# A change to a kernel

A Trainium2 kernel in Tile for eight cores. Each change is traced through the code before it is run; then its result is given, and at the end why.

## The inputs

From the reference program:

~~~python
D_MODEL = 1024
BATCH = 1
SEQ = 512
DEPTH = 1
DEC_BATCH = 1
DEC_SEQ = 256
PAST_LEN = 128
N_HEADS = 8
QK_NOPE = 64
QK_ROPE = 32
V_HEAD = 64
Q_LORA = 384
KV_LORA = 256
ATTN_WIDTH = N_HEADS * V_HEAD
ROPE_THETA = 10000.0
Q_BLOCK = 128
ATTN_SCALE = (QK_NOPE + QK_ROPE) ** -0.5
CONV_CH = D_MODEL - ATTN_WIDTH
CONV_K = 31
CONV_PAD = (CONV_K - 1) // 2
IN_WIDTH = Q_LORA + KV_LORA + QK_ROPE + 2 * CONV_CH
MIX_WIDTH = ATTN_WIDTH + CONV_CH
D_FF = -(-8 * D_MODEL // (3 * 256)) * 256
EPS = 1e-6
kernel_name = "hymba_mla_conformer_encoder"
_first_inputs = setup_float32
_narrow_inputs = setup_float32
~~~

The reference program's inputs, by name, type and shape, before any split over the cores:

~~~text
x_prompt: bfloat16 [1, 512, 1024]
x_sample: bfloat16 [1, 256, 1024]
norm1_g: bfloat16 [1, 1024]
w_in: bfloat16 [1, 1024, 1696]
q_norm_g: bfloat16 [1, 384]
w_uq: bfloat16 [1, 384, 768]
kv_norm_g: bfloat16 [1, 256]
w_ukv: bfloat16 [1, 256, 1024]
dw_w: bfloat16 [1, 31, 512]
dw_b: bfloat16 [1, 512]
conv_ln_g: bfloat16 [1, 512]
conv_ln_b: bfloat16 [1, 512]
attn_out_g: bfloat16 [1, 512]
conv_out_g: bfloat16 [1, 512]
w_out: bfloat16 [1, 1024, 1024]
norm2_g: bfloat16 [1, 1024]
w_gate: bfloat16 [1, 1024, 2816]
w_up: bfloat16 [1, 1024, 2816]
w_down: bfloat16 [1, 2816, 1024]
final_g: bfloat16 [1024]
~~~

## The kernel

This version passes the check below.

~~~python
import numpy as np
import concourse.bass as bass
import concourse.tile as tile
from concourse import mybir
from concourse.libnrt import PhysicalAddress, get_dma_mask_from_physical, logical_to_physical_core_id
BF = mybir.dt.bfloat16
FH = mybir.dt.float16
F32 = mybir.dt.float32
ALU = mybir.AluOpType
AF = mybir.ActivationFunctionType
AX = mybir.AxisListType
ET = mybir.EngineType
G8 = [list(range(8))]
ALL = ("core_a", "core_b", "hbm")
D = 1024
EPS = 1e-6
SCALE = float(96 ** -0.5)
TA, TB = 64, 32
NT = TA + TB
TG = 32
NFF = 11
def input_shard_spec():
    return {
        "x_prompt": (None, ALL, None),
        "x_sample": (None, ALL, None),
        "w_uq": (None, None, ALL),
        "w_ukv": (None, None, ALL),
        "dw_w": (None, None, ALL),
        "dw_b": (None, ALL),
        "w_gate": (None, None, "hbm"),
        "w_up": (None, None, "hbm"),
        "w_down": (None, "hbm", None),
    }
def _route(arm, to_rank):
    lg = arm.logical - arm.logical % 8 + to_rank
    ph = logical_to_physical_core_id(lg, arm.node_id_4, trn_type="TRN2")
    pa = PhysicalAddress.from_phys(ph, node_id=arm.node_id_4)
    mask = get_dma_mask_from_physical(int(arm) % 128, ph)
    return dict(pid=pa.pnc, routing_id=pa.rid), mask
def _first_bits(mask, n):
    bits = [i for i in range(16) if mask >> i & 1][:n]
    assert len(bits) == n
    return sum(1 << b for b in bits)
def _tables():
    inv = (1.0 / (np.float32(10000.0) ** (np.arange(0, 32, 2, dtype=np.float32) / np.float32(32)))).astype(np.float32)
    ang = np.arange(512, dtype=np.float32)[:, None] * inv[None, :]
    cos, sin = np.cos(ang).astype(np.float32), np.sin(ang).astype(np.float32)
    c2 = np.concatenate([cos, cos], 1)
    s2 = np.concatenate([-sin, sin], 1)
    q = np.ones((128, 512), np.float32)
    q[64:96], q[96:128] = c2.T, s2.T
    q *= np.float32(SCALE)
    k = np.zeros((8, NT, 64), np.float32)
    for r in range(8):
        k[r, :TA, :32], k[r, :TA, 32:] = c2[64 * r:64 * r + 64], s2[64 * r:64 * r + 64]
        k[r, TA:, :32], k[r, TA:, 32:] = c2[32 * r:32 * r + 32], s2[32 * r:32 * r + 32]
    return q.astype(np.float16), k
def kernel(tc, ins, outs):
    nc = tc.nc
    V, S, P, T = nc.vector, nc.scalar, nc.gpsimd, nc.tensor
    pid = nc.sync.partition_id()
    qtab_np, ktab_np = _tables()
    qtab_d = nc.inline_tensor(qtab_np, name="qtab_d")
    ktab_d = nc.inline_tensor(ktab_np.reshape(8 * NT, 64), name="ktab_d")
    SYNC = mybir.DependencyInfo(mybir.DependencyClass.Sync, mybir.DependencyReason.DATA)
    w_in = ins["w_in"][0]
    with tc.sbuf_pool(name="const", bufs=1) as cp, \
         tc.sbuf_pool(name="work", bufs=2) as wp, \
         tc.psum_pool(name="ps", bufs=1) as pp, \
         tc.manual_schedule(engines={ET.PE, ET.DVE, ET.Activation, ET.SP}):
        turn = [0]
        def ps(name, cols=512, dt=F32, bank=None):
            if bank is None:
                bank, turn[0] = turn[0], (turn[0] + 1) % 8
            return pp.tile([128, cols], dt, name=name, tag=f"b{bank}")
        xs = cp.tile([NT, D], BF, name="xs")
        nc.sync.dma_start(out=xs[0:TA], in_=ins["x_prompt"][0])
        nc.scalar.dma_start(out=xs[TA:NT], in_=ins["x_sample"][0])
        wA = cp.tile([128, 8, 672], BF, name="wA")
        wc = cp.tile([128, 8, 128], BF, name="wc")
        w_in_v = w_in.rearrange("(p k) n -> p k n", k=8)
        g1 = cp.tile([128, 8], BF, name="g1")
        nc.scalar.dma_start(out=g1[:], in_=ins["norm1_g"][0].rearrange("(p k) -> p k", k=8))
        def ld(out, in_):
            return nc.sync.dma_start(out=out, in_=in_)
        gqkv = cp.tile([128, 6], BF, name="gqkv")
        V.memset(gqkv[:], 1.0)
        ktab = cp.tile([NT, 64], F32, name="ktab")
        wuq = cp.tile([128, 3, 96], BF, name="wuq")
        wukv = cp.tile([128, 2, 128], BF, name="wukv")
        dwl = cp.tile([16, 128], BF, name="dwl")
        V.memset(dwl[:], 0.0)
        dww = ins["dw_w"][0]
        for c in range(4):
            ld(wA[:, 2 * c:2 * c + 2, :], w_in_v[:, 2 * c:2 * c + 2, 0:672])
            if c == 1:
                ld(gqkv[:, 0:2], ins["kv_norm_g"][0].rearrange("(p k) -> p k", k=2))
            if c == 2:
                ld(gqkv[:, 3:6], ins["q_norm_g"][0].rearrange("(p k) -> p k", k=3))
        ld(ktab[:], ktab_d[bass.ds(pid * NT, NT), :])
        ld(dwl[0:16, 0:64], dww[0:31:2, :])
        ld(dwl[0:15, 64:128], dww[1:31:2, :])
        ld(wuq[:], ins["w_uq"][0].rearrange("(p k) n -> p k n", k=3))
        ld(wukv[:], ins["w_ukv"][0].rearrange("(p k) n -> p k n", k=2))
        for c in range(2):
            ld(wc[:, :, 64 * c:64 * c + 64], w_in_v[:, :, bass.ds(pid * 64 + (672 + 512 * c), 64)])
        qtab = cp.tile([128, 512], FH, name="qtab")
        ld(qtab[:], qtab_d[:, :])
        lng = cp.tile([128, 4, 4], BF, name="lng")
        for i, n in enumerate(("conv_ln_g", "conv_ln_b", "conv_out_g", "attn_out_g")):
            ld(lng[:, i, :], ins[n][0].rearrange("(p k) -> p k", k=4))
        dwb = cp.tile([128, 64], BF, name="dwb")
        ld(dwb[:], ins["dw_b"][0:1, :].to_broadcast([128, 64]))
        g2 = cp.tile([128, 8], BF, name="g2")
        ld(g2[:], ins["norm2_g"][0].rearrange("(k p) -> p k", k=8))
        xg = cp.tile([128, 3, 256], BF, name="xg")
        for g in range(3):
            src = (ins["x_sample"][0], ins["x_prompt"][0][0:32], ins["x_prompt"][0][32:64])[g]
            ld(xg[:, g, :], src.rearrange("t (h n) -> h t n", h=4))
        actw = cp.tile([128, 4], F32, name="actw")
        V.memset(actw[:], 0.0)
        S.activation(actw[:], actw[:], AF.Exp)
        zz = cp.tile([128, 512], BF, name="zz")
        V.memset(zz[:], 0.0)
        ident = cp.tile([128, 128], BF, name="ident")
        P.memset(ident[:], 0.0)
        P.affine_select(out=ident[:], in_=ident[:], compare_op=ALU.not_equal, fill=1.0, base=0,
                        pattern=[[-1, 128]], channel_multiplier=1)
        negh = cp.tile([128, 4], F32, name="negh")
        V.memset(negh[:], -0.5)
        onesb = cp.tile([128, 1], BF, name="onesb")
        V.memset(onesb[:], 1.0)
        idenh = cp.tile([128, 128], FH, name="idenh")
        V.tensor_copy(idenh[:], ident[:])
        U = cp.tile([128, 544 + 288], BF, name="U")
        P.memset(U[:], 0.0)
        vaug = cp.tile([128, 6, 65], BF, name="vaug")
        P.memset(vaug[:], 1.0)
        krr = cp.tile([NT, 128], FH, name="krr")
        P.memset(krr[:], 0.0)
        def warm(n):
            pw = ps("pw")
            for i in range(n):
                T.matmul(pw[:, 0:512], lhsT=zz[:, 0:128], rhs=zz[:], start=True, stop=True)
        warm(14)
        def rsq(dst, src, scale, n, eps=EPS):
            t = wp.tile([128, 4], F32, name="rsq_t", tag="rsq_t", bufs=4)
            p = dst.shape[0]
            V.tensor_scalar(t[:p, :n], src, scale, eps, op0=ALU.mult, op1=ALU.add)
            return P.tensor_tensor(dst, t[:p, :n], negh[:p, :n], op=ALU.pow)
        junk = cp.tile([128, D], BF, name="junk")
        ssx = cp.tile([NT, 1], F32, name="ssx")
        S.activation(junk[:NT, :], xs[:], AF.Square, accum_out=ssx[:])
        r1 = cp.tile([NT, 1], F32, name="r1")
        rsq(r1[:], ssx[:], 1.0 / D, 1)
        h1 = cp.tile([NT, D], FH, name="h1")
        V.tensor_scalar(h1[:], xs[:], r1[:], None, op0=ALU.mult)
        xT = cp.tile([128, 8, NT], FH, name="xT")
        for h in range(2):
            pt = ps("pt", 1024, FH)
            for k in range(4):
                T.transpose(pt[:, k * NT:(k + 1) * NT], h1[:, bass.ds(4 * h + k, 128, step=8)], idenh[:NT, :NT])
            xT_i = V.tensor_tensor(xT[:, 4 * h:4 * h + 4, :], pt[:, 0:4 * NT].rearrange("p (k t) -> p k t", k=4),
                            g1[:, 4 * h:4 * h + 4].unsqueeze(2).to_broadcast([128, 4, NT]), op=ALU.mult)
        fold = cp.tile([128, 4, 32], F32, name="fold")
        fold1 = cp.tile([128, 32], F32, name="fold1")
        V.tensor_reduce(fold1[:], ident[:].rearrange("p (h t) -> p t h", h=4), axis=AX.X, op=ALU.add)
        V.tensor_copy(fold[:], fold1[:].unsqueeze(1).to_broadcast([128, 4, 32]))
        fold = fold[:].rearrange("p h t -> p (h t)")
        sel = cp.tile([64, 2, 4, 32], F32, name="sel")
        for g in range(2):
            V.tensor_copy(sel[:, g], ident[0:64, 32 * g:32 * g + 32].unsqueeze(1).to_broadcast([64, 4, 32]))
        xall = cp.tile([128, 8, 8, NT], FH, name="xall", tag="big")
        with tc.collective(replica_groups=G8, shared_outs=[xall[:]], sems=1, stream="xg") as cc:
            n1 = cc.remote_dma_broadcast_einops(xall[:], xT[:], remote_sem=cc.sems[0], repeat="R p c t -> S p R c t")
            cc.wait_inc(cc.sems[0], n1, acquire=[xall[:]])
        warm(2)
        pcq = ps("pcq")
        pkv = ps("pkv")
        for k in range(8):
            T.matmul(pkv[:NT, 0:288], lhsT=xT[:, k, :], rhs=wA[:, k, 384:672], start=k == 0, stop=k == 7)
            T.matmul(pcq[:NT, 0:384], lhsT=xT[:, k, :], rhs=wA[:, k, 0:384], start=k == 0, stop=k == 7)
        warm(4)
        pdw = ps("pdw", 1024, BF)
        T.transpose(pdw[:, 0:16], dwl[:], ident[0:16, 0:16])
        warm(2)
        ssq = cp.tile([NT, 2], F32, name="ssq")
        S.activation(junk[:NT, 0:256], pkv[:NT, 0:256], AF.Square, scale=1.0 / 16.0, accum_out=ssq[:, 1:2])
        S.activation(junk[:NT, 256:640], pcq[:NT, 0:384], AF.Square, scale=float(384 ** -0.5), accum_out=ssq[:, 0:1])
        ka = cp.tile([NT, 32], F32, name="ka")
        kb = cp.tile([NT, 32], F32, name="kb")
        V.tensor_tensor(ka[:], pkv[:NT, 256:288], ktab[:, 0:32], op=ALU.mult)
        V.tensor_tensor(kb[:, 0:16], pkv[:NT, 272:288], ktab[:, 32:48], op=ALU.mult)
        V.tensor_tensor(kb[:, 16:32], pkv[:NT, 256:272], ktab[:, 48:64], op=ALU.mult)
        V.tensor_tensor(krr[:, 64:96], ka[:], kb[:], op=ALU.add)
        V.tensor_tensor(krr[:, 96:128], ka[:], kb[:], op=ALU.add)
        scl = cp.tile([NT, 2], F32, name="scl")
        scl_i = rsq(scl[:], ssq[:], 1.0, 2)
        cqs = cp.tile([NT, 384], FH, name="cqs")
        ckvs = cp.tile([NT, 256], FH, name="ckvs")
        V.tensor_scalar(ckvs[:], pkv[:NT, 0:256], scl[:, 1:2], None, op0=ALU.mult)
        S.activation(cqs[:], pcq[:NT, 0:384], AF.Copy, scale=scl[:, 0:1])
        plt = ps("plt", 1024, FH)
        for c in range(2):
            T.transpose(plt[:, c * NT:(c + 1) * NT], ckvs[:, bass.ds(c, 128, step=2)], idenh[:NT, :NT])
        T.transpose(plt[:, 2 * NT:3 * NT], krr[:], idenh[:NT, :NT])
        for c in range(3):
            T.transpose(plt[:, (3 + c) * NT:(4 + c) * NT], cqs[:, bass.ds(c, 128, step=3)], idenh[:NT, :NT])
        warm(4)
        pl6 = plt[:, 0:6 * NT].rearrange("p (k t) -> p k t", k=6)
        mB = cp.tile([128, 6, TB], FH, name="mB")
        mA = cp.tile([128, 6, TA], FH, name="mA")
        V.tensor_tensor(mB[:], pl6[:, :, TA:NT], gqkv[:].unsqueeze(2).to_broadcast([128, 6, TB]), op=ALU.mult)
        mA_i = V.tensor_tensor(mA[:], pl6[:, :, 0:TA], gqkv[:].unsqueeze(2).to_broadcast([128, 6, TA]), op=ALU.mult)
        wq2 = cp.tile([128, 3, 128], BF, name="wq2")
        S.copy(wq2[:, :, 0:96], wuq[:])
        S.copy(wq2[:, :, 96:112], wuq[:, :, 80:96])
        S.copy(wq2[:, :, 112:128], wuq[:, :, 64:80])
        mask = cp.tile([128, 64], F32, name="mask")
        V.tensor_tensor(mask[:], ident[:, 0:64], ident[:, 64:128], op=ALU.add)
        wcol = cp.tile([128, 16], F32, name="wcol")
        V.tensor_scalar(wcol[:], pdw[:, 0:16], 0.5, None, op0=ALU.mult)
        dg = cp.tile([128, 16, 64], BF, name="dg")
        P.tensor_tensor(dg[:], mask[:].unsqueeze(1).to_broadcast([128, 16, 64]), wcol[:].unsqueeze(2).to_broadcast([128, 16, 64]), op=ALU.mult)
        aB = cp.tile([128, 8, 6, TB], FH, name="aB")
        aA = cp.tile([128, 8, 6, TA], FH, name="aA")
        with tc.collective(replica_groups=G8, shared_outs=[aB[:], aA[:]], sems=2, stream="ag") as cc:
            n1 = cc.remote_dma_broadcast_einops(aB[:], mB[:], remote_sem=cc.sems[0], repeat="R p c t -> S p R c t")
            n2 = cc.remote_dma_broadcast_einops(aA[:], mA[:], remote_sem=cc.sems[1], repeat="R p c t -> S p R c t")
            cc.wait_inc(cc.sems[0], n1, acquire=[aB[:]])
            cc.wait_inc(cc.sems[1], n2, acquire=[aA[:]])
        chain = [mA_i.ins.name] * 4
        def late(out, in_):
            d = nc.sync.dma_start(out=out, in_=in_)
            tc.add_manual_dep(d.ins, chain[-4], SYNC, reason="throttle")
            chain.append(d.ins.name)
        wout = cp.tile([128, 8, D], BF, name="wout")
        w_out = ins["w_out"][0]
        for half in (1, 0):
            v = w_out[512 * half:512 * half + 512].rearrange("(p k) n -> p k n", k=4)
            for j in range(4):
                late(wout[:, 4 * half + j:4 * half + j + 1, :], v[:, j:j + 1, :])
        wg = cp.tile([128, 8, NFF * 128], BF, name="wg")
        wu = cp.tile([128, 8, NFF * 128], BF, name="wu")
        wd = cp.tile([128, NFF, D], BF, name="wd")
        gv = ins["w_gate"][0].rearrange("(k p) n -> p k n", k=8)
        uv = ins["w_up"][0].rearrange("(k p) n -> p k n", k=8)
        dv = ins["w_down"][0].rearrange("(i p) n -> p i n", p=128)
        for lo, hi in ((0, 384), (384, 768), (768, 1152), (1152, 1408)):
            for w, v in ((wg, gv), (wu, uv)):
                for k in (0, 4):
                    late(w[:, k:k + 4, lo:hi], v[:, k:k + 4, lo:hi])
        for i in range(NFF):
            late(wd[:, i:i + 1], dv[:, i:i + 1])
        fg = cp.tile([128, 256], BF, name="fg")
        for h in range(4):
            late(fg[h * 32:(h + 1) * 32], ins["final_g"][None, h * 256:(h + 1) * 256].to_broadcast([32, 256]))
        OPS, BANK = {}, {}
        def op(name, eng, dur, deps, fn, lat=0.0, alloc=None, rd=()):
            assert name not in OPS and all(d in OPS for d in deps), name
            OPS[name] = (eng, dur, tuple(deps), fn, lat, alloc, tuple(rd) + ((alloc,) if alloc else ()))
        def ext(name, at):
            op(name, None, at, (), None)
        def dve(n):
            return 0.07 + n * 1.04e-3
        def act(n):
            return 0.14 + n * 0.83e-3
        for name, at in (("xall", 23.2), ("dg", 24.6), ("agB", 25.6), ("agA", 27.8), ("woC", 32.5), ("woA", 35.7),
                         ("w0", 40.5), ("w1", 45.4), ("w2", 50.2), ("w3", 53.6), ("wd", 62.5)):
            ext(name, at)
        SQ = "BA"
        SEQ = ((0, 256, aB, TB, 2), (256, 512, aA, TA, 4))
        GROUPS = ((0,), (1, 2))
        def rsq_op(name, deps, dst, src, scale, n, rd=()):
            op(name, "D", 0.07, deps, lambda: rsq(dst(), src(), scale, n), lat=0.7 + 0.15 * n, rd=rd)
        th = cp.tile([64, 768], F32, name="th")
        ybs = [cp.tile([128, 2, 64], BF, name="ybB"), cp.tile([128, 4, 64], BF, name="ybA")]
        yts = [cp.tile([TB, 8, 64], BF, name="ytB"), cp.tile([TA, 8, 64], BF, name="ytA")]
        kT = cp.tile([128, 768], FH, name="kT")
        qT = cp.tile([128, 768], FH, name="qT")
        ob = cp.tile([128, 6, 64], BF, name="ob")
        ats = [cp.tile([TB, 8, 64], BF, name="atB"), cp.tile([TA, 8, 64], BF, name="atA")]
        lnf = cp.tile([128, 2, 4], F32, name="lnf")
        cog = cp.tile([128, 4], F32, name="cog")
        def lnprep():
            V.tensor_copy(lnf[:], lng[:, 0:2, :])
            V.tensor_scalar(cog[:], lng[:, 2, :], 0.5, None, op0=ALU.mult)
        op("lnprep", "D", 0.14, ["agB"], lnprep)
        def branch(si):
            q = SQ[si]
            off, n, a, tr, nk = SEQ[si]
            base, ts, o6 = (544, 0)[si], (slice(TA, NT), slice(0, TA))[si], off // 128
            tt = (TB, TA)[si]
            def uproj():
                for k in range(8):
                    T.matmul(BANK["pu" + q][:, 0:n], lhsT=wc[:, k, :], rhs=xall[:, :, k, ts], start=k == 0, stop=k == 7)
            op("u" + q, "P", 8 * n / 1950, ["xall"], uproj, alloc="pu" + q)
            op("th" + q, "A", act(n), ["u" + q], lambda: S.activation(th[:, off:off + n], BANK["pu" + q][64:128, 0:n], AF.Tanh, scale=0.5), rd=["pu" + q])
            op("u1" + q, "D", dve(n), ["th" + q], lambda: V.scalar_tensor_tensor(
                U[0:64, base + 15:base + 15 + n], th[:, off:off + n], 1.0, BANK["pu" + q][0:64, 0:n], op0=ALU.add, op1=ALU.mult), rd=["pu" + q])
            op("u2" + q, "D", 0.07 + n * 0.26e-3, ["u1" + q], lambda: V.tensor_copy(
                U[64:128, base + 14:base + 14 + n], U[0:64, base + 15:base + 15 + n]), lat=0.1)
            def conv(i):
                for tap in range(16):
                    T.matmul(BANK["py" + q][:, i * 64:(i + 1) * 64],
                             lhsT=U[:, bass.ds(base + i + 2 * tap, 128, step=nk)], rhs=dg[:, tap, :],
                             start=tap == 0, stop=tap == 15)
            for i in range(nk):
                op(f"cv{q}{i}", "P", 0.56, ["u2" + q, "dg"] + ([f"cv{q}{i - 1}"] if i else []), lambda i=i: conv(i),
                   alloc=None if i else "py" + q, rd=["py" + q] if i else ())
            def yb():
                V.tensor_tensor(ybs[si][:], BANK["py" + q][:, 0:64 * nk].rearrange("p (i c) -> p i c", i=nk),
                                dwb[:].unsqueeze(1).to_broadcast([128, nk, 64]), op=ALU.add)
                with tc.collective(replica_groups=G8, shared_outs=[yts[si][:]], sems=1, stream=f"yt{si}") as cc:
                    n1 = cc.remote_dma_broadcast_einops(yts[si][:], ybs[si][:], remote_sem=cc.sems[0], rearrange="R (S a) i c -> S (a i) R c")
                    cc.wait_inc(cc.sems[0], n1, acquire=[yts[si][:]])
            op("yb" + q, "D", dve(64 * nk), [f"cv{q}{nk - 1}"], yb, lat=2.7, rd=["py" + q])
            def mk():
                for c in range(2):
                    T.matmul(BANK["pk" + q][0:64, 0:n], lhsT=wukv[:, c, 0:64], rhs=a[:, :, c, :], start=c == 0, stop=c == 1)
            def mq_():
                for c in range(3):
                    T.matmul(BANK["pq" + q][:, 0:n], lhsT=wq2[:, c, :], rhs=a[:, :, 3 + c, :], start=c == 0, stop=c == 2)
            def mvv():
                per = 128 // tr
                for r in range(8):
                    b, kt = r % per, r // per
                    for c in range(2):
                        T.matmul(BANK["pv" + q][b * tr:(b + 1) * tr, kt * 64:(kt + 1) * 64], lhsT=a[:, r, c, :], rhs=wukv[:, c, 64:128], start=c == 0, stop=c == 1)
            op("mk" + q, "P", 2 * n / 1950, ["ag" + q], mk, alloc="pk" + q)
            op("mq" + q, "P", 3 * n / 1950, ["ag" + q], mq_, alloc="pq" + q)
            op("mv" + q, "P", 0.6, ["ag" + q], mvv, alloc="pv" + q)
            op("kc" + q, "A", act(n) * 0.9, ["mk" + q], lambda: S.copy(kT[0:64, off:off + n], BANK["pk" + q][0:64, 0:n]), rd=["pk" + q])
            op("kr" + q, "A", act(n), ["ag" + q], lambda: S.copy(kT[64:128, off:off + n].rearrange("p (r t) -> p r t", r=8), a[64:128, :, 2, :]))
            op("qc" + q, "D", dve(n), ["mq" + q], lambda: V.tensor_tensor(qT[:, off:off + n], BANK["pq" + q][:, 0:n], qtab[:, 0:n], op=ALU.mult), rd=["pq" + q])
            op("vc" + q, "D", dve(64 * nk), ["mv" + q], lambda: V.tensor_copy(
                vaug[:, o6:o6 + nk, 0:64], BANK["pv" + q][:, 0:nk * 64].rearrange("p (k d) -> p k d", k=nk)), rd=["pv" + q])
            nm, pr, prT = {}, {}, {}
            def mx(i):
                nm[i] = cp.tile([128, 1], F32, name=f"nm{q}{i}")
                V.tensor_reduce(nm[i][:], BANK[f"sc{q}{i}"][:, 0:n], axis=AX.X, op=ALU.max, negate=True)
            def ex(i):
                pr[i] = cp.tile([128, n], BF, name=f"pr{q}{i}")
                S.activation(pr[i][:], BANK[f"sc{q}{i}"][:, 0:n], AF.Exp, bias=nm[i][:])
            def fl(i):
                for kt in range(nk):
                    T.transpose(BANK[f"pt{q}{i}"][:, kt * 128:(kt + 1) * 128], pr[i][:, kt * 128:(kt + 1) * 128], ident[:])
            def fc(i, eng):
                prT[i] = cp.tile([128, n], BF, name=f"prT{q}{i}")
                (S.copy if eng == "A" else V.tensor_copy)(prT[i][:], BANK[f"pt{q}{i}"][:, 0:n])
            def pv(i):
                for kt in range(nk):
                    T.matmul(BANK["po" + q][:, i * 65:(i + 1) * 65], lhsT=prT[i][:, kt * 128:(kt + 1) * 128], rhs=vaug[:, o6 + kt, :], start=kt == 0, stop=kt == nk - 1)
            def norm():
                rc = cp.tile([128, nk], F32, name="rc" + q)
                p3 = BANK["po" + q][:, 0:nk * 65].rearrange("p (i c) -> p i c", i=nk)
                V.reciprocal(rc[:], p3[:, :, 64])
                V.tensor_tensor(ob[:, o6:o6 + nk, :], p3[:, :, 0:64], rc[:].unsqueeze(2).to_broadcast([128, nk, 64]), op=ALU.mult)
                with tc.collective(replica_groups=G8, shared_outs=[ats[si][:]], sems=1, stream=f"at{si}") as cc:
                    n1 = cc.remote_dma_broadcast_einops(ats[si][:], ob[:, o6:o6 + nk, :], remote_sem=cc.sems[0], rearrange="R (S a) i c -> S (a i) R c")
                    cc.wait_inc(cc.sems[0], n1, acquire=[ats[si][:]])
            for i in range(nk):
                op(f"sc{q}{i}", "P", 0.05 + n / 1950, ["kc" + q, "kr" + q, "qc" + q], lambda i=i: T.matmul(
                    BANK[f"sc{q}{i}"][:, 0:n], lhsT=qT[:, bass.ds(off + i, 128, step=nk)], rhs=kT[:, off:off + n], start=True, stop=True), alloc=f"sc{q}{i}")
                op(f"mx{q}{i}", "D", dve(n), [f"sc{q}{i}"], lambda i=i: mx(i), rd=[f"sc{q}{i}"])
                op(f"ex{q}{i}", "A", act(n), [f"mx{q}{i}"], lambda i=i: ex(i), rd=[f"sc{q}{i}"])
                op(f"fl{q}{i}", "P", nk * 0.075, [f"ex{q}{i}"], lambda i=i: fl(i), alloc=f"pt{q}{i}")
                eng = "D" if i % 2 == 0 else "A"
                op(f"fc{q}{i}", eng, dve(n) * 0.6 if eng == "D" else act(n) * 0.85, [f"fl{q}{i}"], lambda i=i, e=eng: fc(i, e), rd=[f"pt{q}{i}"])
                op(f"pv{q}{i}", "P", nk * 0.045, [f"fc{q}{i}", "vc" + q] + ([f"pv{q}{i - 1}"] if i else []), lambda i=i: pv(i),
                   alloc=None if i else "po" + q, rd=["po" + q] if i else ())
            op("nr" + q, "D", 0.22 + dve(64 * nk), [f"pv{q}{nk - 1}"], norm, lat=2.8, rd=["po" + q])
            ytf = yts[si][:].rearrange("p r c -> p (r c)")
            mv = cp.tile([tt, 2], F32, name="mv" + q)
            rln = cp.tile([tt, 1], F32, name="rln" + q)
            zn = cp.tile([tt, 512], BF, name="zn" + q)
            vv = cp.tile([128, 4, tt], F32, name="vv" + q)
            tv = cp.tile([128, 4, tt], F32, name="tv" + q)
            u2 = cp.tile([128, 4, tt], BF, name="u2" + q)
            sq = cp.tile([128, 4, tt], BF, name="sq" + q)
            u3 = cp.tile([128, 4, tt], BF, name="u3" + q)
            rut = cp.tile([tt, 1], F32, name="rut" + q)
            ng = len(GROUPS[si])
            ruh = cp.tile([128, ng], F32, name="ruh" + q)
            def bn():
                st6 = cp.tile([tt, 6], F32, name="st6" + q)
                V.bn_stats(st6[:], ytf)
                V.bn_aggr(mv[:], st6[:])
                rsq(rln[:], mv[:, 1:2], 1.0, 1)
            def zT():
                for j in range(4):
                    T.transpose(BANK["pz" + q][:, j * tt:(j + 1) * tt], zn[:, bass.ds(j, 128, step=4)], ident[:tt, :tt])
            def vvf():
                V.tensor_tensor(vv[:], BANK["pz" + q][:, 0:4 * tt].rearrange("p (k t) -> p k t", k=4),
                                lnf[:, 0, :].unsqueeze(2).to_broadcast([128, 4, tt]), op=ALU.mult)
                V.tensor_tensor(vv[:], vv[:], lnf[:, 1, :].unsqueeze(2).to_broadcast([128, 4, tt]), op=ALU.add)
            def pss():
                for j in range(4):
                    T.matmul(BANK["ss" + q][0:tt, 0:1], lhsT=sq[:, j, :], rhs=onesb[:], start=j == 0, stop=j == 3)
            def spread(dst, src):
                for m in range(ng):
                    T.matmul(dst[:, m:m + 1], lhsT=sel[0:tt, m].rearrange("p h t -> p (h t)"), rhs=src, start=True, stop=True)
            def proj(bank, lhs, m, w0):
                for j in range(4):
                    for h in range(4):
                        T.matmul(BANK[bank][h * 32:(h + 1) * 32, 0:256], lhsT=lhs[:, j, 32 * m:32 * m + 32],
                                 rhs=wout[:, w0 + j, h * 256:(h + 1) * 256], start=j == 0, stop=j == 3)
            op("bn" + q, "D", 0.95, ["yb" + q, "lnprep"], bn, lat=0.8)
            op("zn" + q, "D", 0.33, ["bn" + q], lambda: V.tensor_scalar(zn[:], ytf, mv[:, 0:1], rln[:], op0=ALU.subtract, op1=ALU.mult))
            op("zT" + q, "P", 0.25, ["zn" + q], zT, alloc="pz" + q)
            op("vv" + q, "D", 2 * dve(4 * tt) + 0.13, ["zT" + q], vvf, rd=["pz" + q])
            op("tv" + q, "A", act(4 * tt), ["vv" + q], lambda: S.activation(tv[:], vv[:], AF.Tanh, scale=0.5))
            op("us" + q, "D", dve(4 * tt), ["tv" + q], lambda: V.scalar_tensor_tensor(u2[:], tv[:], 1.0, vv[:], op0=ALU.add, op1=ALU.mult))
            op("sq" + q, "A", act(4 * tt), ["us" + q], lambda: S.activation(sq[:], u2[:], AF.Square))
            op("u3" + q, "D", dve(4 * tt), ["us" + q], lambda: V.tensor_tensor(
                u3[:], u2[:], cog[:].unsqueeze(2).to_broadcast([128, 4, tt]), op=ALU.mult))
            op("ss" + q, "P", 0.2, ["sq" + q], pss, alloc="ss" + q)
            rsq_op("rut" + q, ["ss" + q], lambda: rut[:], lambda: BANK["ss" + q][0:tt, 0:1], 0.25 / 512, 1, rd=["ss" + q])
            op("sr" + q, "P", 0.15, ["rut" + q], lambda: spread(BANK["sr" + q], rut[:]), alloc="sr" + q)
            op("ruh" + q, "D", 0.07, ["sr" + q], lambda: V.tensor_copy(ruh[:], BANK["sr" + q][:, 0:ng]), rd=["sr" + q])
            xas, x1s_ = [], []
            for m, g in enumerate(GROUPS[si]):
                xa = cp.tile([128, 256], F32, name=f"x1a{g}")
                xas.append(xa)
                op(f"pu{g}", "P", 0.7, ["u3" + q, "woC"], lambda m=m, g=g: proj(f"pu{g}", u3, m, 4), alloc=f"pu{g}")
                op(f"xa{g}", "D", 0.4, [f"pu{g}", "ruh" + q], lambda m=m, g=g, xa=xa: V.scalar_tensor_tensor(
                    xa[:], BANK[f"pu{g}"][:, 0:256], ruh[:, m:m + 1], xg[:, g, :], op0=ALU.mult, op1=ALU.add), rd=[f"pu{g}"])
            at = ats[si][:].rearrange("p r c -> p (r c)")
            ssa = cp.tile([tt, 1], F32, name="ssa" + q)
            aT = cp.tile([128, 4, tt], BF, name="aT" + q)
            ra = cp.tile([128, ng], F32, name="ra" + q)
            ss2 = cp.tile([128, ng], F32, name="ss2" + q)
            r2 = cp.tile([128, ng], F32, name="r2" + q)
            hp = cp.tile([128, 2, ng, 8, 32], BF, name="hp" + q)
            HP.append(hp)
            jk = cp.tile([128, 512], BF, name="jk" + q)
            def patT():
                for j in range(4):
                    T.transpose(BANK["pa" + q][:, j * tt:(j + 1) * tt], at[:, bass.ds(j, 128, step=4)], ident[:tt, :tt])
            op("ssa" + q, "A", act(512) + 0.09, ["nr" + q], lambda: S.activation(jk[:tt, 0:512], at, AF.Square, accum_out=ssa[:]))
            op("paT" + q, "P", 0.25, ["nr" + q], patT, alloc="pa" + q)
            op("aT" + q, "D", dve(4 * tt), ["paT" + q], lambda: V.tensor_tensor(
                aT[:], BANK["pa" + q][:, 0:4 * tt].rearrange("p (k t) -> p k t", k=4),
                lng[:, 3, :].unsqueeze(2).to_broadcast([128, 4, tt]), op=ALU.mult), rd=["pa" + q])
            op("sa" + q, "P", 0.15, ["ssa" + q], lambda: spread(BANK["sa" + q], ssa[:]), alloc="sa" + q)
            rsq_op("ra" + q, ["sa" + q], lambda: ra[:], lambda: BANK["sa" + q][:, 0:ng], 1.0 / 512, ng, rd=["sa" + q])
            for m, g in enumerate(GROUPS[si]):
                x1 = cp.tile([128, 256], F32, name=f"x1{g}")
                x1s_.append(x1)
                X1.append(x1)
                op(f"pm{g}", "P", 0.7, ["aT" + q, "woA"], lambda m=m, g=g: proj(f"pm{g}", aT, m, 0), alloc=f"pm{g}")
                op(f"x1{g}", "D", 0.4, [f"pm{g}", "ra" + q, f"xa{g}"], lambda m=m, g=g: V.scalar_tensor_tensor(
                    x1s_[m][:], BANK[f"pm{g}"][:, 0:256], ra[:, m:m + 1], xas[m][:], op0=ALU.mult, op1=ALU.add), rd=[f"pm{g}"])
                op(f"s2{g}", "A", act(256) + 0.09, [f"x1{g}"], lambda m=m: S.activation(
                    jk[:, 0:256], x1s_[m][:], AF.Square, accum_out=ss2[:, m:m + 1]))
            op("pf" + q, "P", 0.15, [f"s2{g}" for g in GROUPS[si]], lambda: T.matmul(
                BANK["pf" + q][:, 0:ng], lhsT=fold, rhs=ss2[:], start=True, stop=True), alloc="pf" + q)
            rsq_op("r2" + q, ["pf" + q], lambda: r2[:], lambda: BANK["pf" + q][:, 0:ng], 1.0 / D, ng, rd=["pf" + q])
            h2s = []
            def phT(m, g):
                for c in range(2):
                    T.transpose(BANK[f"ph{g}"][:, c * 128:(c + 1) * 128], h2s[m][:, c * 128:(c + 1) * 128], ident[:])
            def hpf(m, g):
                V.tensor_tensor(hp[:, 0, m].rearrange("p (h c) t -> p c h t", h=4),
                                BANK[f"ph{g}"][:, 0:256].rearrange("p (c h t) -> p c h t", c=2, h=4),
                                g2[:].rearrange("p (h c) -> p c h", h=4).unsqueeze(3).to_broadcast([128, 2, 4, 32]), op=ALU.mult)
                if m == ng - 1:
                    with tc.collective(replica_groups=G8, shared_outs=[hp[:, 1]], sems=1, stream=f"hx{si}") as cc:
                        for arm in tc.SwitchCoreId([ET.Pool], n=128):
                            to, mask_ = _route(arm, (arm.logical % 8) ^ 1)
                            cc.remote_dma(hp[:, 1].rearrange("p a k t -> p (a k t)"), hp[:, 0].rearrange("p a k t -> p (a k t)"),
                                          remote_sem=cc.sems[0], dma_engine_mask=_first_bits(mask_, 16), **to)
                        cc.wait_inc(cc.sems[0], 16, acquire=[hp[:, 1]], expected_ns=2000)
            for m, g in enumerate(GROUPS[si]):
                h2 = cp.tile([128, 256], BF, name=f"h2{g}")
                h2s.append(h2)
                op(f"h2{g}", "D", 0.27, ["r2" + q], lambda m=m: V.tensor_scalar(h2s[m][:], x1s_[m][:], r2[:, m:m + 1], None, op0=ALU.mult))
                op(f"ph{g}", "P", 0.2, [f"h2{g}"], lambda m=m, g=g: phT(m, g), alloc=f"ph{g}")
                op(f"hp{g}", "D", 0.34, [f"ph{g}"] + ([f"hp{g - 1}"] if m else []), lambda m=m, g=g: hpf(m, g), lat=2.5 if m == ng - 1 else 0.0, rd=[f"ph{g}"])
            nt = 64 * ng
            hh = cp.tile([128, NFF, 2, ng, 32], BF, name="hh" + q)
            HH.append(hh)
            tg = {}
            def gu(i):
                for w, ww in enumerate((wg, wu)):
                    for k in range(8):
                        T.matmul(BANK[f"gu{q}{i}"][:, w * nt:(w + 1) * nt], lhsT=ww[:, k, i * 128:(i + 1) * 128], rhs=hp[:, :, :, k, :], start=k == 0, stop=k == 7)
            def gt(i):
                tg[i] = wp.tile([128, 128], F32, name="tg", bufs=8)
                S.activation(tg[i][:, 0:nt], BANK[f"gu{q}{i}"][:, 0:nt], AF.Tanh, scale=0.5)
            def gh(i):
                tu = wp.tile([128, 128], F32, name="tu", bufs=2)
                V.scalar_tensor_tensor(tu[:, 0:nt], tg[i][:, 0:nt], 1.0, BANK[f"gu{q}{i}"][:, 0:nt], op0=ALU.add, op1=ALU.mult)
                V.tensor_tensor(hh[:, i].rearrange("p a b c -> p (a b c)"), tu[:, 0:nt], BANK[f"gu{q}{i}"][:, nt:2 * nt], op=ALU.mult)
            for i in range(NFF):
                op(f"gu{q}{i}", "P", 16 * nt / 1950, [f"hp{GROUPS[si][-1]}", f"w{i // 3}"] + ([f"gu{q}{i - 1}"] if i else []), lambda i=i: gu(i), alloc=f"gu{q}{i}")
                op(f"gt{q}{i}", "A", act(nt), [f"gu{q}{i}"], lambda i=i: gt(i), rd=[f"gu{q}{i}"])
                op(f"gh{q}{i}", "D", 2 * dve(nt) + 0.13, [f"gt{q}{i}"], lambda i=i: gh(i), rd=[f"gu{q}{i}"])
        HP, X1, HH, GALL = [], [], [], []
        branch(0)
        branch(1)
        def tail(g):
            si, gg = ((0, 0), (1, 0), (1, 1))[g]
            hh, q = HH[si], SQ[si]
            x2 = cp.tile([128, 256], F32, name=f"x2{g}")
            x3 = cp.tile([128, 256], F32, name=f"x3{g}")
            sp = cp.tile([128, 256], BF, name=f"sp{g}")
            rp = cp.tile([128, 256], BF, name=f"rp{g}")
            yo = cp.tile([128, 256], BF, name=f"yo{g}")
            ss3 = cp.tile([128, 1], F32, name=f"ss3{g}")
            r3 = cp.tile([128, 1], F32, name=f"r3{g}")
            j3 = cp.tile([128, 256], BF, name=f"j3{g}")
            def down(bank, which):
                for i in range(NFF):
                    for h in range(4):
                        T.matmul(BANK[bank][h * 32:(h + 1) * 32, 0:256], lhsT=hh[:, i, which, gg, :],
                                 rhs=wd[:, i, h * 256:(h + 1) * 256], start=i == 0, stop=i == NFF - 1)
            def send():
                S.copy(sp[:], BANK[f"dp{g}"][:, 0:256])
                with tc.collective(replica_groups=G8, shared_outs=[rp[:]], sems=1, stream=f"rx{g}") as cc:
                    for arm in tc.SwitchCoreId([ET.Pool], n=128):
                        to, mask_ = _route(arm, (arm.logical % 8) ^ 1)
                        cc.remote_dma(rp[:], sp[:], remote_sem=cc.sems[0], dma_engine_mask=_first_bits(mask_, 16), **to)
                    cc.wait_inc(cc.sems[0], 16, acquire=[rp[:]], expected_ns=2000)
            def out():
                V.scalar_tensor_tensor(yo[:], x3[:], r3[:], fg[:], op0=ALU.mult, op1=ALU.mult)
                if not GALL:
                    GALL.append(cp.tile([128, 3, 8, 256], BF, name="gall", tag="big"))
                ga = GALL[0][:, g]
                with tc.collective(replica_groups=G8, shared_outs=[ga], sems=1, stream=f"ga{g}") as cc:
                    n1 = cc.remote_dma_broadcast_einops(ga, yo[:], remote_sem=cc.sems[0], repeat="R p n -> S p R n")
                    cc.wait_inc(cc.sems[0], n1, acquire=[ga])
                for h in range(4):
                    dst = outs[(1, 0, 0)[g]][0].rearrange("(r t) n -> t r n", r=8)
                    dst = dst[(0, 0, 32)[g]:(0, 0, 32)[g] + 32, :, h * 256:(h + 1) * 256]
                    nc.sync.dma_start(out=dst, in_=ga[h * 32:(h + 1) * 32])
            op(f"dp{g}", "P", 1.5, [f"gh{q}{NFF - 1}", "wd"], lambda: down(f"dp{g}", 1), alloc=f"dp{g}")
            op(f"sp{g}", "A", act(256), [f"dp{g}"], send, lat=2.5, rd=[f"dp{g}"])
            op(f"do{g}", "P", 1.5, [f"dp{g}"], lambda: down(f"do{g}", 0), alloc=f"do{g}")
            op(f"x2{g}", "D", 0.34, [f"sp{g}"], lambda: V.scalar_tensor_tensor(x2[:], rp[:], 0.5, X1[g][:], op0=ALU.mult, op1=ALU.add))
            op(f"x3{g}", "D", 0.34, [f"x2{g}", f"do{g}"], lambda: V.scalar_tensor_tensor(
                x3[:], BANK[f"do{g}"][:, 0:256], 0.5, x2[:], op0=ALU.mult, op1=ALU.add), rd=[f"do{g}"])
            op(f"s3{g}", "A", act(256) + 0.09, [f"x3{g}"], lambda: S.activation(j3[:], x3[:], AF.Square, accum_out=ss3[:]))
            op(f"pf{g}", "P", 0.15, [f"s3{g}"], lambda: T.matmul(BANK[f"pf{g}"][:, 0:1], lhsT=fold, rhs=ss3[:], start=True, stop=True), alloc=f"pf{g}")
            rsq_op(f"r3{g}", [f"pf{g}"], lambda: r3[:], lambda: BANK[f"pf{g}"][:, 0:1], 1.0 / D, 1, rd=[f"pf{g}"])
            op(f"yo{g}", "D", 0.4, [f"r3{g}"], out, lat=8.0)
        for g in range(3):
            tail(g)
        names = list(OPS)
        rank = {}
        for n in reversed(names):
            rank[n] = OPS[n][1] * (OPS[n][0] is not None) + OPS[n][4] + 0.2
        succ = {n: [] for n in names}
        for n in names:
            for d in OPS[n][2]:
                succ[d].append(n)
        for n in reversed(names):
            rank[n] += max((rank[m] for m in succ[n]), default=0.0)
        first = ("pu0", "xa0", "pm0", "x10", "s20", "h20", "ph0", "hp0")
        for n in names:
            if (n.rstrip("0123456789")[-1:] == "B" or n in first) and n[0] != "g":
                rank[n] += 25.0
        end, busy = {}, {"P": 22.0, "D": 22.0, "A": 22.0}
        left = {}
        for n in names:
            for b in set(OPS[n][6]):
                left[b] = left.get(b, 0) + 1
        slots = [[22.0, None] for _ in range(8)]
        where, order, todo = {}, [], []
        for n in names:
            if OPS[n][0] is None:
                end[n] = OPS[n][1]
            else:
                todo.append(n)
        F16 = {f"pz{q}" for q in SQ} | {f"pa{q}" for q in SQ} | {f"ph{g}" for g in range(3)}
        def start_of(n):
            eng, _, deps, _, _, alloc, _ = OPS[n]
            t = busy[eng]
            for d in deps:
                de = OPS[d][0]
                t = max(t, end[d] + (OPS[d][4] if de else 0.0) + (0.07 if de == eng else 0.0 if de is None else 0.25 if "P" in (de, eng) else 0.12))
            if alloc:
                free = [s[0] for s in slots if s[1] is None]
                if not free:
                    return None
                t = max(t, min(free) + 0.1)
            return t
        while todo:
            cand = [(start_of(n), n) for n in todo if all(d in end for d in OPS[n][2])]
            cand = [c for c in cand if c[0] is not None]
            t0 = min(c[0] for c in cand)
            n = max((c for c in cand if c[0] <= t0 + 0.1), key=lambda c: rank[c[1]])[1]
            t = start_of(n)
            eng, dur, _, _, _, alloc, rd = OPS[n]
            end[n] = busy[eng] = t + dur
            if alloc:
                s_ = min((s for s in slots if s[1] is None), key=lambda s: s[0])
                s_[1] = alloc
                where[alloc] = slots.index(s_)
            for b in set(rd):
                left[b] -= 1
                if not left[b]:
                    slots[where[b]][:] = [max(end[n], slots[where[b]][0]), None]
                else:
                    slots[where[b]][0] = max(end[n], slots[where[b]][0])
            order.append(n)
            todo.remove(n)
        for n in order:
            alloc = OPS[n][5]
            if alloc:
                half = alloc in F16 or alloc[:2] == "pt"
                BANK[alloc] = ps("k_" + alloc, 1024 if half else 512, BF if half else F32, bank=where[alloc])
            OPS[n][3]()
~~~

## The check

Each version is built for the chip and then run in the instruction-level simulator with its race detector on. The run must end, and the outputs must be finite and agree with the reference within bounds. A version can fail by a data race, a semaphore race, a deadlock, NaN or inf, wrong values, a read of memory that it has not written, or a refusal by the build. The simulator fills memory that was never written with NaN and refuses most reads of bytes that still belong to an earlier tile. Tile gives a tile its slot at its first write; tiles of one tag take their slots in the order in which the code first writes them, while other ready work may be reordered; a deadlock over slots is found when the kernel is built. The race detector takes semaphore waits and drains, with what follows from them, as order. Queue order serves between TensorE's matmuls and transposes, except in the row-tile case below; on another engine it does not order a compute instruction's write after an earlier compute instruction's read, whatever the distance. It also counts as data races, when nothing orders them, two engines on one PSUM bank and 32-partition quadrant, reads included; two matmuls from different row tiles of one tiling mode into one bank and quadrant; and two Pool instructions in which different Q7 cores both read or both write the same 16 partitions, the cores being counted from each operand's start partition. A wait on an engine's compute instruction covers its earlier compute instructions. Most reads of SBUF or PSUM bytes last written under another tensor's name are refused, padding included.

## Change 1, to the kernel above

~~~diff
--- before.py
+++ after.py
@@ -528,8 +528,12 @@
                     GALL.append(cp.tile([128, 3, 8, 256], BF, name="gall", tag="big"))
                 ga = GALL[0][:, g]
                 with tc.collective(replica_groups=G8, shared_outs=[ga], sems=1, stream=f"ga{g}") as cc:
-                    n1 = cc.remote_dma_broadcast_einops(ga, yo[:], remote_sem=cc.sems[0], repeat="R p n -> S p R n")
-                    cc.wait_inc(cc.sems[0], n1, acquire=[ga])
+                    for arm in tc.SwitchCoreId([ET.Pool], n=128):
+                        r = arm.logical % 8
+                        to, mask_ = _route(arm, 0)
+                        cc.remote_dma(ga[:, r], yo[:], remote_sem=cc.sems[0], dma_engine_mask=_first_bits(mask_, 8), **to)
+                        if r == 0:
+                            cc.wait_inc(cc.sems[0], 8 * 8, acquire=[ga], expected_ns=2000)
                 for h in range(4):
                     dst = outs[(1, 0, 0)[g]][0].rearrange("(r t) n -> t r n", r=8)
                     dst = dst[(0, 0, 32)[g]:(0, 0, 32)[g] + 32, :, h * 256:(h + 1) * 256]
~~~

### Trace

1. The diff has one hunk, inside `out()`, called once per group g = 0, 1, 2.
 - It removes `remote_dma_broadcast_einops(ga, yo[:], ...)` and the wait of `n1` that every core ran.
 - It adds a Pool `SwitchCoreId` with a `remote_dma` of `yo[:]` into `ga[:, r]`, always routed to rank 0, with 8 DMA engines.
 - It moves `wait_inc(cc.sems[0], 8 * 8, acquire=[ga], ...)` under `if r == 0`.
 - It touches `yo`, `gall` (tag `big`) and `cc.sems[0]` of stream `ga{g}`. The four output DMAs per group are unchanged.

2. Shapes and operands. `GALL[0]` is [128, 3, 8, 256] BF, `ga` is [128, 8, 256], `ga[:, r]` is [128, 256], and `yo` is [128, 256] BF. For r = 0, 3 and 7 the columns are 0:256, 768:1024 and 1792:2048 of 2048. All are in bounds, both dtypes are BF, and both sides are SBUF. This closes.

3. Does the semaphore count agree? The passing pair exchanges use `_first_bits(mask_, 16)` and wait for 16, so that code counts one increment per selected engine. Eight engines from each of eight senders give 64 on rank 0, which equals `8 * 8`. Each sender's target slice is distinct, so no two writes overlap. Rank 0 can reach 64 only when all eight senders have finished.
 On ranks 1 to 7 no increments arrive and no wait is issued, so the printed lines show no starved wait there.

4. Is the mask legal? `assert len(bits) == n` requires at least 8 set bits for every source routed to rank 0, including rank 0 to itself. The mask function's body is left out. The passing code shows 16 bits for the neighbour route `^ 1`, but nothing for longer routes or self. That stays open; no failure follows from it.

5. Who writes `gall` before the output DMAs read it? On rank 0, trips r = 0 to 7 fill all eight slices of `ga`, and the wait acquires `ga`. The read there has its data.
 On rank 1, arm r = 1 runs `_route(arm, 0)`, which sets the destination core to rank 0. The local address expression `ga[:, 1]` names the place on rank 0, not local bytes. Rank 1's own `gall` therefore receives nothing from itself. Rank 3 and rank 7 likewise send to rank 0.
 No arm ever routes to a rank other than 0, so ranks 1 to 7 receive no bytes in any of the three groups.

6. Do ranks 1 to 7 still read it? The loop `for h in range(4)` lies outside the switch and issues `nc.sync.dma_start(out=dst, in_=ga[h * 32:(h + 1) * 32])` with no rank condition. So every core reads all 128 partitions of `ga`: h = 0 reads partitions 0:32, h = 3 reads 96:128, each 8 × 256 elements. Whether the check compares only rank 0's outputs does not matter to this read: the instruction executes on each core.

7. What do those bytes hold? `gall` uses `tag="big"` in the `bufs=1` pool `const`, the tag of `xall`. Per partition `xall` has 8·8·96·2 = 12288 bytes and `gall` has 3·8·256·2 = 12288 bytes. The slot is exactly the one the first gather filled as `xall`. On ranks 1 to 7 the bytes read were last written under `xall`'s name.
 Could declaring `shared_outs=[ga]` or acquiring count as a write of bytes? Neither moves data, and the `acquire` sits only in arm r = 0. The check refuses most reads of bytes last written under another name, so the read is refused before finite wrong values can be compared. NaN is less fitting, because the slot was filled with finite values.

8. Is there a race on rank 0 from slot reuse? `xall` is last read by the matmuls of `uA` and `uB`, and the remote writes land on rank 0 much later. The collective keeps `shared_outs=[ga]`, the same declaration as before; its handshake body is not printed. Each group has its own stream and its own `ga` slice, so a later group does not rewrite an earlier one.
 A possible fault remains over the builder's view of a wait present in only one arm: the output DMAs on SP depend on the Pool switch. The builder's handling of that is left out, so nothing is concluded.

9. Weighing. The certain fault is the unguarded output read on ranks 1 to 7, whose `gall` bytes nobody writes and which still belong to `xall`. It is met on every schedule at the first group's `out()` on those cores. A build refusal from the mask assertion or the partial wait is possible but unsupported; wrong values would follow only if the stale read were let through. The forecast is a refused read of another tile's data.

Verdict before the run: it reads memory that it has not written, or goes out of bounds (chance of passing: 7 in 100).

### Result

The version read memory that it had not written, or went out of bounds.

~~~text
concourse.bass_interp.WorkerFailure: Worker process crashed during simulation: 7 (exit code 1)
Worker 7 raised RuntimeError: Attempt to read data for sbuf tensor gall_2398 (id: 216) accessed memory that's potentially conflicting with
- xall_215 (line 173, id: 38)
~~~

## Why change 1 failed

Another version passed the same check. Against the failing version:

~~~diff
--- before.py
+++ after.py
@@ -76,7 +76,7 @@
         xs = cp.tile([NT, D], BF, name="xs")
         nc.sync.dma_start(out=xs[0:TA], in_=ins["x_prompt"][0])
         nc.scalar.dma_start(out=xs[TA:NT], in_=ins["x_sample"][0])
-        wA = cp.tile([128, 8, 672], BF, name="wA")
+        wA = cp.tile([128, 8, 672], BF, name="wA", tag="big")
         wc = cp.tile([128, 8, 128], BF, name="wc")
         w_in_v = w_in.rearrange("(p k) n -> p k n", k=8)
         g1 = cp.tile([128, 8], BF, name="g1")
@@ -170,7 +170,7 @@
         sel = cp.tile([64, 2, 4, 32], F32, name="sel")
         for g in range(2):
             V.tensor_copy(sel[:, g], ident[0:64, 32 * g:32 * g + 32].unsqueeze(1).to_broadcast([64, 4, 32]))
-        xall = cp.tile([128, 8, 8, NT], FH, name="xall", tag="big")
+        xall = cp.tile([128, 8, 8, NT], FH, name="xall")
         with tc.collective(replica_groups=G8, shared_outs=[xall[:]], sems=1, stream="xg") as cc:
             n1 = cc.remote_dma_broadcast_einops(xall[:], xT[:], remote_sem=cc.sems[0], repeat="R p c t -> S p R c t")
             cc.wait_inc(cc.sems[0], n1, acquire=[xall[:]])
@@ -255,6 +255,9 @@
         fg = cp.tile([128, 256], BF, name="fg")
         for h in range(4):
             late(fg[h * 32:(h + 1) * 32], ins["final_g"][None, h * 256:(h + 1) * 256].to_broadcast([32, 256]))
+        gall = cp.tile([128, 3, 8, 256], BF, name="gall", tag="big")
+        for g in range(3):
+            P.memset(gall[:, g].rearrange("p r n -> p (r n)").bitcast(F32), 0.0)
         OPS, BANK = {}, {}
         def op(name, eng, dur, deps, fn, lat=0.0, alloc=None, rd=()):
             assert name not in OPS and all(d in OPS for d in deps), name
@@ -525,7 +528,7 @@
             def out():
                 V.scalar_tensor_tensor(yo[:], x3[:], r3[:], fg[:], op0=ALU.mult, op1=ALU.mult)
                 if not GALL:
-                    GALL.append(cp.tile([128, 3, 8, 256], BF, name="gall", tag="big"))
+                    GALL.append(gall)
                 ga = GALL[0][:, g]
                 with tc.collective(replica_groups=G8, shared_outs=[ga], sems=1, stream=f"ga{g}") as cc:
                     for arm in tc.SwitchCoreId([ET.Pool], n=128):
~~~

After change 1 every arm calls `_route(arm, 0)`, so all eight pushes into `ga[:, r]` land on rank 0; ranks 1 to 7 receive nothing. The loop issuing `nc.sync.dma_start(out=dst, in_=ga[h * 32:(h + 1) * 32])` stands after the switch, with no rank condition, so those cores still read `gall`. There the bytes last belonged to `xall`: both tiles have `tag="big"` in a `bufs=1` pool and both take 12288 bytes per partition. `shared_outs` and `acquire` move no data. Worker 7 names exactly this pair; the group is not named, likely the first output issued. The deciding rule is in the check's text: most reads of bytes last written under another tensor's name are refused.

In the starting kernel the broadcast filled `ga` on every core. In the repair, `P.memset(gall[:, g]...)` writes all three groups locally and `GALL.append(gall)` makes `out()` use that tile. Moving `big` from `xall` to `wA`, whose readers are all written before the memset, lets `gall` be written before the later `xall` matmuls.

This defines the bytes but does not restore the gather: ranks 1 to 7 store zeros. In change 1's version the DMA would store stale `xall` values on a chip. Whether that harms anyone depends on which cores' outputs are consumed, which is not printed; not run.

The trace in hindsight. Steps 5 to 7 decided it, and the message confirms the `gall`/`xall` pair; 12288 bytes for each tile recounts correctly. Step 3 is false in "no wait is issued" for ranks 1 to 7: their output DMAs come after the join, so they wait for the largest arm total, 64, with the join padding those arms up to it. `wait_inc` itself executes nothing by default, on rank 0 too, so the wait of `n1` that step 1 says "every core ran" was only declared there and was held by the output DMAs. Step 5's "On rank 0, trips r = 0 to 7 fill all eight slices" holds for the bytes on rank 0 but not for what rank 0 executes: rank 0 runs only its r = 0 arm; the eight senders fill one slice each.

Steps 4 and 8 rested on left-out lines. The mask assertion and the one-arm wait did not stop this build, and the passing version retains both. No second fault was established.

To carry over. When a broadcast to all cores becomes a push to one rank, check every read after the switch that still runs on all cores: on the ranks that receive nothing, either the read needs a rank condition that skips it or the tile needs a local write under its own name; otherwise the read meets memory never written or, as here, the slot's previous tile.
